# Moving the normalisation of x between the MLA layer and the second block from the Vector engine to the Scalar engine, with the Vector engine's order of work rearranged to match

A Trainium2 kernel in raw Bass, reviewed for correctness before it was run.

## The reference

~~~python
import jax, jax.numpy as jnp
from jax import lax
import numpy as np
D_MODEL = 2048
BATCH = 1
SEQ = 256
DEPTH = 2
CHUNK = 64
N_MIXERS = 2
N_A = (DEPTH + N_MIXERS - 1) // N_MIXERS
N_B = DEPTH // N_MIXERS
NORM_EPS = 1e-6
SGU_BLOCK = 128
SGU_WIDTH = 2 * D_MODEL
SGU_GROUPS = 16
SGU_GROUP_DIM = SGU_WIDTH // SGU_GROUPS
MLA_HEADS = 16
Q_LORA_RANK = 448
KV_LORA_RANK = 512
QK_NOPE_DIM = 128
QK_ROPE_DIM = 64
V_HEAD_DIM = 128
MLA_WIDTH = MLA_HEADS * V_HEAD_DIM
ROPE_THETA = 10000.0
Q_BLOCK = 128
def rms_norm(x, g):
    xf = x.astype(jnp.float32)
    y = xf * lax.rsqrt(jnp.mean(xf * xf, axis=-1, keepdims=True) + NORM_EPS)
    return (y * g.astype(jnp.float32)).astype(x.dtype)
def layer_norm(x, g):
    xf = x.astype(jnp.float32)
    mu = jnp.mean(xf, axis=-1, keepdims=True)
    var = jnp.mean(jnp.square(xf - mu), axis=-1, keepdims=True)
    return ((xf - mu) * lax.rsqrt(var + NORM_EPS) * g.astype(jnp.float32)).astype(x.dtype)
def apply_rope(x, cos, sin):
    xf = x.astype(jnp.float32)
    x1, x2 = jnp.split(xf, 2, axis=-1)
    return jnp.concatenate([x1 * cos - x2 * sin, x1 * sin + x2 * cos], axis=-1).astype(x.dtype)
def sgu_mixer(h, w_in, norm_g, w_s, b_s, w_out):
    B, S, _ = h.shape
    u, v, z = jnp.split(h @ w_in, 3, axis=-1)
    u = jax.nn.gelu(u, approximate=False)
    v = layer_norm(jax.nn.gelu(v, approximate=False), norm_g)
    t_chunk = jnp.arange(SGU_BLOCK) // CHUNK
    mask = (t_chunk[None, :] <= t_chunk[:, None]).astype(w_s.dtype)
    w = w_s * mask[None]
    vb = v.reshape(B, S // SGU_BLOCK, SGU_BLOCK, SGU_GROUPS, SGU_GROUP_DIM)
    vm = jnp.einsum('gts,bnsgc->bntgc', w, vb) + b_s.T[:, :, None]
    y = u * vm.reshape(B, S, SGU_WIDTH) * jax.nn.silu(z)
    return y @ w_out
def chunk_causal_attention(q_nope, q_rope, k_nope, k_rope, v):
    B, S, H, _ = q_nope.shape
    nqb = S // Q_BLOCK
    scale = (QK_NOPE_DIM + QK_ROPE_DIM) ** -0.5
    k_chunk = jnp.arange(S) // CHUNK
    def to_blocks(t):
        return jnp.moveaxis(t.reshape(B, nqb, Q_BLOCK, *t.shape[2:]), 1, 0)
    def one_block(args):
        idx, qn, qr = args
        s = (jnp.einsum('bqhd,bkhd->bhqk', qn, k_nope)
             + jnp.einsum('bqhd,bkd->bhqk', qr, k_rope)).astype(jnp.float32) * scale
        q_chunk = (idx * Q_BLOCK + jnp.arange(Q_BLOCK)) // CHUNK
        mask = k_chunk[None, :] <= q_chunk[:, None]
        p = jax.nn.softmax(jnp.where(mask, s, -1e30), axis=-1).astype(v.dtype)
        return jnp.einsum('bhqk,bkhd->bqhd', p, v)
    out = lax.map(one_block, (jnp.arange(nqb), to_blocks(q_nope), to_blocks(q_rope)))
    return jnp.moveaxis(out, 0, 1).reshape(B, S, H, V_HEAD_DIM)
def mla_mixer(h, w_in, q_norm_g, kv_norm_g, w_uq, w_ukv, w_out):
    B, S, _ = h.shape
    o1 = Q_LORA_RANK
    o2 = o1 + KV_LORA_RANK
    o3 = o2 + QK_ROPE_DIM
    cq, ckv, k_rope, z = jnp.split(h @ w_in, [o1, o2, o3], axis=-1)
    q = (rms_norm(cq, q_norm_g) @ w_uq).reshape(B, S, MLA_HEADS, QK_NOPE_DIM + QK_ROPE_DIM)
    kv = (rms_norm(ckv, kv_norm_g) @ w_ukv).reshape(B, S, MLA_HEADS, QK_NOPE_DIM + V_HEAD_DIM)
    q_nope, q_rope = q[..., :QK_NOPE_DIM], q[..., QK_NOPE_DIM:]
    k_nope, v = kv[..., :QK_NOPE_DIM], kv[..., QK_NOPE_DIM:]
    pos = jnp.arange(S, dtype=jnp.float32)
    inv_freq = ROPE_THETA ** (-jnp.arange(0, QK_ROPE_DIM, 2, dtype=jnp.float32) / QK_ROPE_DIM)
    ang = pos[:, None] * inv_freq[None, :]
    cos, sin = jnp.cos(ang), jnp.sin(ang)
    q_rope = apply_rope(q_rope, cos[:, None, :], sin[:, None, :])
    k_rope = apply_rope(k_rope, cos, sin)
    o = chunk_causal_attention(q_nope, q_rope, k_nope, k_rope, v)
    y = o.reshape(B, S, MLA_WIDTH) * jax.nn.silu(z)
    return y @ w_out
def first_inputs(seed: int = 0) -> dict:
    key = jax.random.key(seed)
    ks = jax.random.split(key, 17)
    f32 = jnp.float32
    D = D_MODEL
    def nrm(k, shape, s):
        return jax.random.normal(k, shape, f32) * s
    def gain(k, shape):
        return 1.0 + 0.05 * jax.random.normal(k, shape, f32)
    mla_in_cols = Q_LORA_RANK + KV_LORA_RANK + QK_ROPE_DIM + MLA_WIDTH
    return {
        'x': nrm(ks[0], (BATCH, SEQ, D), 1.0),
        'c': nrm(ks[1], (BATCH, D), 1.0),
        'ada_w': nrm(ks[2], (DEPTH, D, 3 * D), 0.5 * D ** -0.5),
        'ada_b': nrm(ks[3], (DEPTH, 3 * D), 0.01),
        'pre_g': gain(ks[4], (DEPTH, D)),
        'post_g': gain(ks[5], (DEPTH, D)),
        'sgu_w_in': nrm(ks[6], (N_A, D, 3 * SGU_WIDTH), D ** -0.5),
        'sgu_norm_g': gain(ks[7], (N_A, SGU_WIDTH)),
        'sgu_w_s': nrm(ks[8], (N_A, SGU_GROUPS, SGU_BLOCK, SGU_BLOCK), SGU_BLOCK ** -0.5),
        'sgu_b_s': gain(ks[9], (N_A, SGU_GROUPS, SGU_BLOCK)),
        'sgu_w_out': nrm(ks[10], (N_A, SGU_WIDTH, D), SGU_WIDTH ** -0.5),
        'mla_w_in': nrm(ks[11], (N_B, D, mla_in_cols), D ** -0.5),
        'mla_q_norm_g': gain(ks[12], (N_B, Q_LORA_RANK)),
        'mla_kv_norm_g': gain(ks[13], (N_B, KV_LORA_RANK)),
        'mla_w_uq': nrm(ks[14], (N_B, Q_LORA_RANK, MLA_HEADS * (QK_NOPE_DIM + QK_ROPE_DIM)), Q_LORA_RANK ** -0.5),
        'mla_w_ukv': nrm(ks[15], (N_B, KV_LORA_RANK, MLA_HEADS * (QK_NOPE_DIM + V_HEAD_DIM)), KV_LORA_RANK ** -0.5),
        'mla_w_out': nrm(ks[16], (N_B, MLA_WIDTH, D), MLA_WIDTH ** -0.5),
    }
def first_block(x, c, ada_w, ada_b, pre_g, post_g, sgu_w_in, sgu_norm_g, sgu_w_s, sgu_b_s, sgu_w_out,
              mla_w_in, mla_q_norm_g, mla_kv_norm_g, mla_w_uq, mla_w_ukv, mla_w_out):
    cond = jax.nn.silu(c)
    for i in range(DEPTH):
        mod = cond @ ada_w[i] + ada_b[i]
        shift, scale, gate = jnp.split(mod, 3, axis=-1)
        h = rms_norm(x, pre_g[i]) * (1 + scale[:, None, :]) + shift[:, None, :]
        j = i // N_MIXERS
        if i % N_MIXERS == 0:
            y = sgu_mixer(h, sgu_w_in[j], sgu_norm_g[j], sgu_w_s[j], sgu_b_s[j], sgu_w_out[j])
        else:
            y = mla_mixer(h, mla_w_in[j], mla_q_norm_g[j], mla_kv_norm_g[j], mla_w_uq[j], mla_w_ukv[j], mla_w_out[j])
        x = x + gate[:, None, :] * rms_norm(y, post_g[i])
    return x
DEPTH_2 = 1
HG_HEADS = 8
HG_KDIM = 128
HG_VDIM = 128
HG_QF = HG_HEADS * HG_KDIM
HG_WIDTH = HG_HEADS * HG_VDIM
HG_CHUNK = 64
AT_HEADS = 16
AT_KV_HEADS = 2
AT_HEAD_DIM = 64
AT_GROUP = AT_HEADS // AT_KV_HEADS
AT_WIDTH = AT_HEADS * AT_HEAD_DIM
AT_KV_WIDTH = AT_KV_HEADS * AT_HEAD_DIM
WINDOW = 128
BLOCK = 128
D_FF = 4 * D_MODEL
EPS = 1e-6
SPLIT_SIZES = (HG_QF, HG_QF, HG_WIDTH, HG_WIDTH, AT_WIDTH, AT_KV_WIDTH, AT_KV_WIDTH, D_MODEL, D_MODEL)
D_IN = sum(SPLIT_SIZES)
def rmsnorm(x, g):
    xf = x.astype(jnp.float32)
    y = xf * lax.rsqrt(jnp.mean(xf * xf, axis=-1, keepdims=True) + EPS)
    return (y * g.astype(jnp.float32)).astype(x.dtype)
def alibi_slopes(n):
    return jnp.asarray(2.0 ** (-8.0 * (np.arange(n, dtype=np.float32) + 1.0) / n), dtype=jnp.float32)
def hgrn2(q, f_logit, i, lb):
    bsz, t_len, _ = q.shape
    n_chunks = t_len // HG_CHUNK
    c = HG_CHUNK
    lb = lb.astype(jnp.float32)
    qf = jax.nn.silu(q.astype(jnp.float32))
    fg = lb + (1.0 - lb) * jax.nn.sigmoid(f_logit.astype(jnp.float32))
    kf = 1.0 - fg
    logf = jnp.log(fg)
    def chunks(a, d):
        return a.reshape(bsz, n_chunks, c, HG_HEADS, d).transpose(0, 1, 3, 2, 4)
    q_c = chunks(qf, HG_KDIM)
    k_c = chunks(kf, HG_KDIM)
    g_c = chunks(logf, HG_KDIM)
    v_c = chunks(i.astype(jnp.float32), HG_VDIM)
    cum = jnp.cumsum(g_c, axis=3)
    ref = cum[:, :, :, c // 2 - 1:c // 2]
    a = jnp.einsum('bnhck,bnhsk->bnhcs', q_c * jnp.exp(cum - ref), k_c * jnp.exp(ref - cum))
    causal = jnp.tril(jnp.ones((c, c), dtype=bool))
    a = jnp.where(causal, a, 0.0)
    o_intra = jnp.einsum('bnhcs,bnhsv->bnhcv', a, v_c)
    last = cum[:, :, :, -1:]
    q_out = q_c * jnp.exp(cum)
    k_state = k_c * jnp.exp(last - cum)
    decay_last = jnp.exp(last[:, :, :, 0, :])
    def step(state, xs):
        qo, ks, vs, dl = xs
        o = jnp.einsum('bhck,bhkv->bhcv', qo, state)
        state = dl[..., None] * state + jnp.einsum('bhck,bhcv->bhkv', ks, vs)
        return state, o
    xs = (jnp.moveaxis(q_out, 1, 0), jnp.moveaxis(k_state, 1, 0),
          jnp.moveaxis(v_c, 1, 0), jnp.moveaxis(decay_last, 1, 0))
    s0 = jnp.zeros((bsz, HG_HEADS, HG_KDIM, HG_VDIM), jnp.float32)
    _, o_inter = lax.scan(step, s0, xs)
    o = o_intra + jnp.moveaxis(o_inter, 0, 1)
    return o.transpose(0, 1, 3, 2, 4).reshape(bsz, t_len, HG_HEADS, HG_VDIM)
def swa_sinks(q, k, v, sinks):
    bsz, t_len = q.shape[0], q.shape[1]
    nb = t_len // BLOCK
    qb = q.reshape(bsz, nb, BLOCK, AT_KV_HEADS, AT_GROUP, AT_HEAD_DIM)
    pad = jnp.zeros((bsz, BLOCK, AT_KV_HEADS, AT_HEAD_DIM), k.dtype)
    def band(a):
        ap = jnp.concatenate([pad, a], axis=1).reshape(bsz, nb + 1, BLOCK, AT_KV_HEADS, AT_HEAD_DIM)
        return jnp.concatenate([ap[:, :-1], ap[:, 1:]], axis=2)
    kb = band(k)
    vb = band(v)
    scale = AT_HEAD_DIM ** -0.5
    s = jnp.einsum('bnqhgd,bnkhd->bnhgqk', qb, kb).astype(jnp.float32) * scale
    qi = jnp.arange(BLOCK)[:, None]
    kj = jnp.arange(2 * BLOCK)[None, :]
    dist = qi + BLOCK - kj
    in_band = (dist >= 0) & (dist < WINDOW)
    blk = jnp.arange(nb)[:, None, None]
    valid = in_band[None] & ((blk > 0) | (kj[None] >= BLOCK))
    slopes = alibi_slopes(AT_HEADS)
    bias = -slopes[:, None, None] * dist.astype(jnp.float32)[None]
    s = s + bias.reshape(AT_KV_HEADS, AT_GROUP, BLOCK, 2 * BLOCK)[None, None]
    s = jnp.where(valid[None, :, None, None], s, -jnp.inf)
    sink = sinks.astype(jnp.float32).reshape(AT_KV_HEADS, AT_GROUP)[None, None, :, :, None, None]
    m = jnp.maximum(jnp.max(s, axis=-1, keepdims=True), sink)
    p = jnp.exp(s - m)
    p = p / (jnp.sum(p, axis=-1, keepdims=True) + jnp.exp(sink - m))
    o = jnp.einsum('bnhgqk,bnkhd->bnqhgd', p.astype(v.dtype), vb)
    return o.reshape(bsz, t_len, AT_WIDTH)
def second_inputs(seed: int = 0) -> dict:
    key = jax.random.key(seed)
    ks = jax.random.split(key, 14)
    f32 = jnp.float32
    L = DEPTH_2
    return {
        "x": jax.random.normal(ks[0], (BATCH, SEQ, D_MODEL), f32),
        "norm_mix": 1.0 + 0.1 * jax.random.normal(ks[1], (L, D_MODEL), f32),
        "w_in": jax.random.normal(ks[2], (L, D_MODEL, D_IN), f32) * D_MODEL ** -0.5,
        "lb_logits": 0.5 * jax.random.normal(ks[3], (L, HG_QF), f32),
        "hg_norm": 1.0 + 0.1 * jax.random.normal(ks[4], (L, HG_VDIM), f32),
        "q_norm": 1.0 + 0.1 * jax.random.normal(ks[5], (L, AT_HEAD_DIM), f32),
        "k_norm": 1.0 + 0.1 * jax.random.normal(ks[6], (L, AT_HEAD_DIM), f32),
        "sinks": 0.5 * jax.random.normal(ks[7], (L, AT_HEADS), f32),
        "w_hg_out": jax.random.normal(ks[8], (L, HG_WIDTH, D_MODEL), f32) * HG_WIDTH ** -0.5,
        "w_at_out": jax.random.normal(ks[9], (L, AT_WIDTH, D_MODEL), f32) * AT_WIDTH ** -0.5,
        "w_out": jax.random.normal(ks[10], (L, D_MODEL, D_MODEL), f32) * D_MODEL ** -0.5,
        "norm_ffn": 1.0 + 0.1 * jax.random.normal(ks[11], (L, D_MODEL), f32),
        "w_up": jax.random.normal(ks[12], (L, D_MODEL, D_FF), f32) * D_MODEL ** -0.5,
        "w_down": jax.random.normal(ks[13], (L, D_FF, D_MODEL), f32) * (0.5 * D_FF ** -0.5),
    }
def second_block(x, norm_mix, w_in, lb_logits, hg_norm, q_norm, k_norm, sinks,
              w_hg_out, w_at_out, w_out, norm_ffn, w_up, w_down):
    bsz, t_len, _ = x.shape
    lbp = jax.nn.softmax(lb_logits.astype(jnp.float32), axis=0)
    lower_bounds = jnp.cumsum(lbp, axis=0) - lbp[0:1]
    offsets = [int(v) for v in np.cumsum(SPLIT_SIZES)[:-1]]
    for l in range(DEPTH_2):
        h = rmsnorm(x, norm_mix[l])
        z = h @ w_in[l]
        hq, hf, hi, hgate, aq, ak, av, g_hg, g_at = jnp.split(z, offsets, axis=-1)
        o_hg = hgrn2(hq, hf, hi, lower_bounds[l]).astype(x.dtype)
        o_hg = rmsnorm(o_hg, hg_norm[l]) * jax.nn.silu(hgate.reshape(bsz, t_len, HG_HEADS, HG_VDIM))
        y_hg = o_hg.reshape(bsz, t_len, HG_WIDTH) @ w_hg_out[l]
        qa = rmsnorm(aq.reshape(bsz, t_len, AT_HEADS, AT_HEAD_DIM), q_norm[l])
        ka = rmsnorm(ak.reshape(bsz, t_len, AT_KV_HEADS, AT_HEAD_DIM), k_norm[l])
        va = av.reshape(bsz, t_len, AT_KV_HEADS, AT_HEAD_DIM)
        y_at = swa_sinks(qa, ka, va, sinks[l]) @ w_at_out[l]
        mixed = jax.nn.sigmoid(g_hg) * y_hg + jax.nn.sigmoid(g_at) * y_at
        x = x + mixed @ w_out[l]
        h2 = rmsnorm(x, norm_ffn[l])
        x = x + jnp.square(jax.nn.relu(h2 @ w_up[l])) @ w_down[l]
    return x
def setup_inputs(seed=0):
    out = dict(first_inputs(seed))
    for name, value in second_inputs(seed + 1).items():
        if name != "x":
            out[name + "_2"] = value
    return out
def reference(
    x, c, ada_w, ada_b, pre_g, post_g, sgu_w_in, sgu_norm_g, sgu_w_s, sgu_b_s, sgu_w_out,
    mla_w_in, mla_q_norm_g, mla_kv_norm_g, mla_w_uq, mla_w_ukv, mla_w_out, norm_mix_2, w_in_2,
    lb_logits_2, hg_norm_2, q_norm_2, k_norm_2, sinks_2, w_hg_out_2, w_at_out_2, w_out_2,
    norm_ffn_2, w_up_2, w_down_2,
):
    x = first_block(
        x, c, ada_w, ada_b, pre_g, post_g, sgu_w_in, sgu_norm_g, sgu_w_s, sgu_b_s, sgu_w_out,
        mla_w_in, mla_q_norm_g, mla_kv_norm_g, mla_w_uq, mla_w_ukv, mla_w_out,
    )
    return second_block(
        x, norm_mix_2, w_in_2, lb_logits_2, hg_norm_2, q_norm_2, k_norm_2, sinks_2, w_hg_out_2,
        w_at_out_2, w_out_2, norm_ffn_2, w_up_2, w_down_2,
    )
_drawn_inputs = setup_inputs
def setup_inputs(seed=0):
    import zlib
    import numpy as np
    out = dict(_drawn_inputs(seed))
    spreads = {}
    factors = {'ada_b': 2.765,
     'sgu_norm_g': 5.411,
     'sgu_b_s': 4.506,
     'mla_q_norm_g': 7.779,
     'mla_kv_norm_g': 3.465,
     'q_norm_2': 3.831,
     'k_norm_2': 5.216,
     'sinks_2': 27.317}
    for name, (base, spread) in spreads.items():
        noise = np.random.default_rng([zlib.crc32(name.encode()), seed]).standard_normal(out[name].shape)
        drawn = base * np.exp(spread * noise) if base else spread * noise
        out[name] = __import__('jax').numpy.asarray(drawn.astype(out[name].dtype))
    for name, factor in factors.items():
        out[name] = (out[name] * factor).astype(out[name].dtype)
    return out
~~~

## The kernel before

This version passed the check below.

Parts that the change does not touch are left out, as marked.

~~~python
from collections import namedtuple
from contextlib import ExitStack, contextmanager
import concourse.bass as bass
import numpy as np
from concourse import mybir
ALU = mybir.AluOpType
ACT = mybir.ActivationFunctionType
F32 = mybir.dt.float32
F32R = mybir.dt.float32r
BF16 = mybir.dt.bfloat16
U32 = mybir.dt.uint32
AX = mybir.AxisListType.X
P = 128
T = 2
S = 256
D = 2048
KT = D // P
W2 = 4096
NB = 512
EPS = 1e-6
RAWS = 4
CHUNKS = 4
CW = 1024
AHEAD = 3
LAND = 96
MLA_SCALE = (128 + 64) ** -0.5
NEG = -1e30
QK_HEADS = ((16, 18), (0, 8), (8, 16))
C_ID, C_TRI, C_ROPE, C_MASK, C_DIST, C_SLOPE, C_SIN, C_EVEN, C_END = 0, 128, 256, 512, 896, 1280, 1296, 1552, 1554
A_C, A_PRE, A_POST, A_MIX, A_FFN, A_KVG, A_ROWS = 0, 16, 48, 80, 96, 112, 116
B_ADA, B_BS, B_QG, B_ROWS = 0, 96, 112, 116
# ... lines 32 to 73 left out
ADA_HEAD = 8
PHASES, PHASE_W, PHASE_A, LAST_A = 4, 12, 8, 4
GROUPS, LATE = 8, 4
GROUP_AFTER = {4: 1, 14: 2, 24: 3, 36: 4, 46: 5, 58: 6, 66: 7}
SUMMED_AFTER = (3, 4, 5, 6, 8, 9, 11, 12, 14, 15, 16, 17, 19, 20, 21, 22, 25, 26, 27, 28, 29, 30, 31, 32)
U_FIRST, U_LAST = 64, 80
FIRST = PHASES * PHASE_W
MIXED, HEADS_W = 128, 137
PARTIAL = 2 * 3 * PHASE_W
STAGED = PARTIAL + 2 * 59
BEFORE_FFN = STAGED - 8 * 8
LAST_BANKS = 0
SPATIAL = (0, 4, 1, 5, 2, 6, 3, 7)
HEADS = 16
HEADS_C = 2 * HEADS_W
# ... lines 89 to 102 left out
HEAD_CHUNKS = head_chunks()
# ... lines 104 to 106 left out
PIECES = ((0, 0), (0, 1), (1, 0), (1, 1), (0, 2), (1, 2), (0, 3), (1, 3))
PAIRS = tuple((t, p) for t in range(2) for p in range(4)) + tuple((t, p) for p in range(4, 8) for t in range(2))
TILE_PAIRS = tuple((t, p) for t in range(2) for p in range(8))
# ... lines 110 to 129 left out
OPENING = opening_chunks()
SPATIAL_AFTER = tuple(next(q for q, c in enumerate(OPENING) if c.turn == 2 * PHASE_W + j and c.ends) for j in range(0, 8, 2))
XT_BANKS = (3, 4, 2, 3, 4, 4, 4, 4)
# ... lines 133 to 143 left out
OPENING_SLABS = opening_slabs()
OPENING_RAW = {slab[1]: r for r, slab in enumerate(OPENING_SLABS) if slab[0] == "w"}
# ... lines 146 to 154 left out
FFN_UNITS = tuple(("out", 0, p) for p in range(2)) + tuple((kind, c - (kind == "down"), p) for c in range(4) for kind in ("up", "down")[:1 + (0 < c < 3)] for p in range(2)) + tuple(
    ("down", 2, p) for p in range(2)) + (("down", 3, 0),) + tuple(("last", 3, b) for b in range(2, 4))
PAIR_CHUNKS = (("a", 1), ("p", 0), ("a", 0), ("p", 1), ("a", 0), ("p", 2), ("a", 1), ("p", 3), ("b", 1), ("p", 4), ("b", 0), ("p", 5), ("a", 0),
               ("q", 0), ("q", 1), ("q", 2), ("q", 3), ("q", 4), ("q", 5))
PAIR_SLABS = ("a", "p0", "b", "p1", "p2", "q0", "q1", "q2")
BLOCK_CHUNKS = tuple(("d", k) for k in range(8))
BLOCK_SLABS = ("d0", "d1", "d2", "d3")
FFN_CHUNK = 550
PAIR = len(PAIR_CHUNKS)
MIX_BANKS = ((2, 3, 0, 1, 6), (0, 1, 2, 3, 6)) * 8 + ((6, 7, 0, 1, 2),)
TURN_AFTER = (6, 10, 14, 17)
# ... lines 166 to 190 left out
FFN_LOADS, FFN_PLACES = ffn_plan()
# ... lines 192 to 199 left out
LAST_READS = last_reads()
def build(nc, d, out):
    ctx = ExitStack()
    with ctx:
        def sb(name, shape, dt=F32):
            return ctx.enter_context(nc.sbuf_tensor(name, shape, dt))
        def sem(name):
            return ctx.enter_context(nc.semaphore(name))
# ... lines 208 to 214 left out
        gate_out = nc.dram_tensor("gate_out", (2, KT, P), F32, kind="Internal").ap()
# ... lines 216 to 229 left out
        a_hi = ctx.enter_context(nc.sbuf_tensor("a_hi", [P, KT, S], F32R, align_bytes=2 * CW))
        a_lo = ctx.enter_context(nc.sbuf_tensor("a_lo", [P, KT, S], F32R, align_bytes=2 * CW))
        hi = ctx.enter_context(nc.sbuf_tensor("hi", [P, CHUNKS, CW], F32R, align_bytes=2 * CW))
        lo = ctx.enter_context(nc.sbuf_tensor("lo", [P, CHUNKS, CW], F32R, align_bytes=2 * CW))
        x = sb("x", [P, T, D])
        v = sb("v", [P, T, W2])
        with nc.sbuf_tensor("y", [P, T, D], F32) as y:
            pass
        sum_hi = ctx.enter_context(nc.sbuf_tensor("sum_hi", [P, 2, 4, S], F32R))
        sum_lo = ctx.enter_context(nc.sbuf_tensor("sum_lo", [P, 2, 4, S], F32R))
# ... lines 240 to 243 left out
        with nc.sbuf_tensor("ws", [P, 16, P], F32) as ws, nc.sbuf_tensor("wt", [P, 16, P], F32) as wt, \
                nc.sbuf_tensor("gain", [P, W2], F32) as gain:
            xt = gain[:, :].rearrange("p (k s) -> p k s", k=KT)
        with ExitStack() as over:
            def ov(name, shape):
                return over.enter_context(nc.sbuf_tensor(name, shape, F32))
# ... lines 250 to 257 left out
            h_junk = over.enter_context(nc.sbuf_tensor("h_junk", [P, T, P], BF16))
# ... lines 259 to 265 left out
        b_hi = ctx.enter_context(nc.sbuf_tensor("b_hi", [P, KT, S], F32R, align_bytes=2 * CW))
        b_lo = ctx.enter_context(nc.sbuf_tensor("b_lo", [P, KT, S], F32R, align_bytes=2 * CW))
# ... lines 268 to 290 left out
        ps = ctx.enter_context(nc.psum_tensor("ps", [P, 8, NB], F32))
# ... lines 292 to 484 left out
        def hi_planned(act, q):
# ... lines 486 to 489 left out
            act.wait_ge(chunk_used, q + 1)
            nc.scalar.activation(by_rows(hi[:, q % CHUNKS, :]), raw_piece(place), ACT.Copy).then_inc(hi_ready, 1)
        def hi_next(act, n, ahead=AHEAD):
            q = n.chunk.base + ahead
# ... lines 494 to 502 left out
            nc.scalar.activation(hi[:, q % CHUNKS, 0:width], raw[:, r % RAWS, q % 2 * CW:q % 2 * CW + width],
                                 ACT.Copy).then_inc(hi_ready, 1)
        def act_steps(act, n, k, last=False):
            for s in range(k):
                if not last or s < k - AHEAD:
                    hi_next(act, n)
                n.chunk.base += 1
        def act_result(act, n, dst, func=ACT.Copy, aset=None, width=NB, normed=False):
            act.wait_ge(chunk_used, n.chunk.at(CHUNKS))
            if normed:
                act.wait_ge(n_rstd, n.nrm.base)
            for t in range(T):
                s = n.acc.base // 2 % 2 if aset is None else aset
                if dst is None:
                    act.wait_ge(stage_free, n.stg.at(t + 1))
                to = stage[:, t, :] if dst is None else dst(t)
                nc.scalar.activation(to, ps[:, 2 * s + t, 0:width], func, scale=rstd[:, t:t + 1] if normed else 1.0).then_inc(acc_free, 1)
            n.acc.base += 2
            if dst is None:
                n.stg.base += 2
        def mla_out(act, h):
            act.wait_ge(m_pv, 1 + h + 1)
            act.wait_ge(m_rcp, h + 1)
            for t in range(T):
                nc.scalar.activation(v[:, t, D + h * P:D + (h + 1) * P], ps[:, 5, t * P:(t + 1) * P], ACT.Copy,
                                     scale=m_rec[:, t:t + 1]).then_inc(m_out, 1)
        def act_pairs(act, n, n_turns, dst, func=ACT.Copy, raws=8, last=False):
            add = dict(raw=raws, chunk=16, acc=4, stg=0 if dst else 4)
            with turns(act, n, n_turns, **add) as i:
# ... lines 532 to 577 left out
        def act_squares(act, n, src, ready=None):
            for t in range(T):
                if ready is not None:
                    act.wait_ge(x_updated, ready + t + 1)
                one = src(t)
                if n.sq.base or t:
# ... lines 584 to 586 left out
        def act_root(act, n):
            act.wait_ge(n_var, n.nrm.base + 1)
            if n.nrm.base:
                act.wait_ge(n_rstd, n.nrm.base)
            nc.scalar.activation(sd[:, :], var[:, :], ACT.Sqrt).then_inc(n_sd, 1)
            n.nrm.base += 1
        def act_split(act, n, groups, dst, w=P, scale=None, modulated=False, fresh=False, bank=4):
            for g in range(groups):
                if modulated:
                    n.kept.base += 1
                    act.wait_ge(t_kept, n.kept.base)
                    source = tf[0:w, n.tg.base % 2, :]
                else:
                    act.wait_ge(t_turned, n.tg.base + 1)
                    source = ps[0:w, bank + n.tg.base % 2, :]
                if g == 0 and not fresh:
                    act.wait_ge(chunk_used, n.chunk.base + CHUNKS)
                if scale is None:
                    ins = nc.scalar.activation(dst[0:w, 2 * g:2 * g + 2, :], source.rearrange("p (k s) -> p k s", k=2), ACT.Copy)
                else:
                    for e in range(2):
                        ins = nc.scalar.activation(dst[0:w, 2 * g + e, :], source[:, e * S:(e + 1) * S], ACT.Copy, scale=scale(2 * g + e))
                ins.then_inc(t_hi, 1)
                n.tg.base += 1
        def act_tile_root(act, n, t):
            act.wait_ge(n_var, n.nrm.base + 1)
            act.wait_ge(n_rstd, n.nrm.base)
            nc.scalar.activation(sd[:, t:t + 1], var[:, t:t + 1], ACT.Sqrt).then_inc(n_sd, 1)
            n.nrm.base += 1
        def act_tile_square(act, n, t, s):
            act.wait_ge(block_sq, n.bsq.at(1))
            act.wait_ge(n_ss, n.sq.base)
            nc.scalar.activation(tile_junk[:, 0:NB], ps[:, 2 * s + t, :], ACT.Square, accum_out=bss[:, t, 3:4]).then_inc(block_sq, 1)
            n.bsq.base += 1
        def act_gated_square(act, t, b):
            nc.scalar.activation(gated_parts[:, 2 * b + t, :], y[:, t, b * NB:(b + 1) * NB], ACT.Square,
                                 accum_out=gx[:, t, 0, b:b + 1]).then_inc(gated_sq, 1)
        def act_block_gated(act, layer, b):
            act.wait_ge(y_gated, 6 * layer + 2 * b + 2)
            if layer:
                act.wait_ge(gated_sq, 8)
            for t in range(T):
                act_gated_square(act, t, b)
        def act_pair(act, n, i, t, p, layer, rounds_only=False):
            act.wait_ge(t_turned, n.tg.base + 1)
            to = slice(t * P, (t + 1) * P)
            for e in range(0 if rounds_only else 2):
                k, bank = 2 * p + e, ps[:, 4 + i % 4, e * P:(e + 1) * P]
                if layer is None:
                    ins = nc.scalar.activation(a_hi[:, k, to], bank, ACT.Copy, scale=va[:, A_MIX + k:A_MIX + k + 1])
                else:
                    if i >= 4 and e == 0:
                        act.wait_ge(t_lo, n.tg.base - 3)
                    ins = nc.scalar.activation(turned_x[:, i % 4, e, :], bank, ACT.Identity,
                                               bias=mod[:, layer, k:k + 1], scale=hscale[:, k:k + 1])
            if layer is not None:
                if not rounds_only:
                    ins.then_inc(t_kept, 1)
                n.kept.base += 1
                act.wait_ge(t_kept, n.kept.base)
                ins = nc.scalar.activation(a_hi[:, 2 * p:2 * p + 2, to], turned_x[:, i % 4, :, :], ACT.Copy)
            ins.then_inc(t_hi, 1)
            n.tg.base += 1
        def act_mixed_pair(act, n, up=None, between=None, late=None):
            place = FFN_PLACES[n.chunk.base]
            first = n.chunk.base
            def relu(t, second):
                one = v[:, t, up + second * NB:up + (second + 1) * NB]
                nc.scalar.activation(one, one, ACT.Relu, scale=rstd[:, t:t + 1]).then_inc(up_relu, 1)
            for s in range(PAIR):
                hi_next(act, n)
                n.chunk.base += 1
                if s == 1 and late:
                    late()
                if s == 2:
                    act.wait_ge(chunk_used, CHUNKS + first + 1)
                    act.wait_ge(acc_free, n.acc.at(4))
                    nc.scalar.activation(first_kept, ps[:, MIX_BANKS[place.pair][0], :], ACT.Copy).then_inc(p1_kept, 1)
                if up is not None and s in (13, 14):
                    act.wait_ge(acc_free, n.acc.at(s - 8))
                    act.wait_ge(n_rstd, n.nrm.base)
                    relu(s - 13, 0)
                if between and s in between:
# ... lines 670 to 678 left out
        def act_sums(act, k, x_set):
            act.wait_ge(x_mixed, k)
            nc.scalar.activation(sum_hi[:, x_set, :, :], sums, ACT.Copy).then_inc(x_mixed_hi, 1)
        @block.scalar
        def _(act):
# ... lines 684 to 690 left out
            act_root(act, n)
            act.wait_ge(n_rstd, n.nrm.base)
            for c0, c1 in ((0, NB), (NB, D)):
                for t in range(T):
                    ins = nc.scalar.activation(y[:, t, c0:c1], x[:, t, c0:c1], ACT.Copy, scale=rstd[:, t:t + 1])
                ins.then_inc(n_out, 1)
            def x_turned(g):
                act.wait_ge(t_turned, g + 1)
                nc.scalar.activation(xt[:, 2 * g:2 * g + 2, :], ps[:, XT_BANKS[g], :].rearrange("p (k s) -> p k s", k=2), ACT.Copy).then_inc(xt_kept, 1)
            def modulated(g):
                act.wait_ge(scales, g + 1)
                if g >= 2:
                    act.wait_ge(t_lo, g - 1)
                for k in range(2 * g, 2 * g + 2):
                    ins = nc.scalar.activation(tf[:, g % 2, k % 2 * S:(k % 2 + 1) * S], xt[:, k, :], ACT.Identity,
                                               bias=mod[:, 0, k:k + 1], scale=hscale[:, k:k + 1])
                ins.then_inc(t_kept, 1)
                act_split(act, n, 1, a_hi[:, 2 * g:2 * g + 2, :], modulated=True, fresh=True)
            def scaled(k):
# ... lines 710 to 712 left out
                for t in range(T):
                    piece = v[:, t, g * NB:(g + 1) * NB]
                    nc.scalar.activation(piece, piece, ACT.Identity, bias=nmr[:, t:t + 1], scale=rstd[:, t:t + 1]).then_inc(ln_scaled, 1)
            def gelu(j):
                for t in range(T):
# ... lines 718 to 778 left out
            act_pairs(act, n, 2, None, ACT.Silu, raws=12)
            act_blocks_turning(act, n, a_hi, ACT.Copy, lambda b, t: y[:, t, b * NB:(b + 1) * NB], evicted=3)
            for b, banks in enumerate((0, 2, 0)):
                act_steps(act, n, 6 if b else 8)
# ... lines 783 to 827 left out
            act_steps(act, n, 6)
            act_split(act, n, 2, b_hi[:, 4:8, :], scale=lambda k: va[:, A_KVG + k:A_KVG + k + 1], fresh=True)
            act_steps(act, n, 2)
            act_result(act, n, lambda t: v[:, t, D:D + 448], width=448)
# ... lines 832 to 836 left out
            def keys_kept():
                act.wait_ge(chunk_used, n.chunk.base + 1 + CHUNKS)
                for e in range(2):
                    nc.scalar.activation(m_kn[:, e * NB:(e + 1) * NB], ps[:, e, :], ACT.Copy).then_inc(m_kn_kept, 1)
            def values_kept(g):
                act.wait_ge(m_pv, 1 + 4 * g)
                for t in range(T):
                    nc.scalar.activation(m_v[:, t, :], ps[:, t, :], ACT.Copy).then_inc(m_v_kept, 1)
            def query_kept():
                nc.scalar.activation(m_qn, ps[:, 4, 0:S], ACT.Copy).then_inc(m_qn_kept, 1)
            def exped(h):
                act.wait_ge(m_maxed, h + 1)
# ... lines 849 to 857 left out
            act_steps(act, n, 1)
            act_split(act, n, 2, b_hi, 112, scale=lambda k: vb[0:112, B_QG + k:B_QG + k + 1], fresh=True)
            act_steps(act, n, 2)
            act.wait_ge(chunk_used, n.chunk.base + CHUNKS)
# ... lines 862 to 888 left out
                    gates_kept(h // 4)
                    act_steps(act, n, 2)
            act_steps(act, n, 1)
            n.chunk.base -= 1
            gates_kept(3)
            n.chunk.base += 1
            act_steps(act, n, 2)
            mla_out(act, HEADS - 1)
            act_steps(act, n, 1)
            place = turned_place(12)
            act_split(act, n, 1, b_hi[:, place:place + 2, :], fresh=True)
            act_steps(act, n, 1)
            act_split(act, n, 1, b_hi[:, place + 2:place + 4, :], fresh=True)
            act_steps(act, n, 3)
            act_block_squared(act, n, 0)
            for b in range(1, 3):
                act_steps(act, n, 4)
                if b == 1:
                    act.wait_ge(lb_diff, 1)
                    nc.scalar.activation(oml, oml, ACT.Exp).then_inc(lb_exp, 1)
                act_steps(act, n, 4)
                act_block_squared(act, n, b)
                act_block_gated(act, 1, b - 1)
            nc.scalar.activation(early[:, :], ones[:, :], ACT.Sqrt)
            act_steps(act, n, 5)
            act_block_gated(act, 1, 2)
            banks = n.acc.base // 2 % 2
            act.wait_ge(half_done, 2)
            act_tile_square(act, n, 0, banks)
            act_tile_root(act, n, 0)
            act.wait_ge(acc_free, n.acc.base + 5)
            act_gated_square(act, 0, 3)
            act_tile_root(act, n, 0)
            act_steps(act, n, 1)
            pairs = lambda *which: [act_pair(act, n, i, *TILE_PAIRS[i], None) for i in which]
            pairs(0)
            act.wait_ge(chunk_used, n.chunk.base + 2 + CHUNKS)
            act_tile_square(act, n, 1, banks)
            act_tile_root(act, n, 1)
            pairs(1)
            act.wait_ge(acc_free, n.acc.base + 6)
            act_gated_square(act, 1, 3)
            n.acc.base += 2
            act_steps(act, n, 1)
            pairs(2, 3)
            act_tile_root(act, n, 1)
            pairs(4, 5)
            act_steps(act, n, 2)
            pairs(6, 7, 8, 9, 10, 11)
            act_steps(act, n, 1)
            pairs(12, 13)
            act_steps(act, n, 1)
            pairs(14, 15)
            act_steps(act, n, 1)
            def head_roots(k):
                h0, h1 = QK_HEADS[k]
                act.wait_ge(q_ss, k + 1)
                nc.scalar.activation(nrm[:, 1, :, h0:h1], nrm[:, 0, :, h0:h1], ACT.Sqrt).then_inc(q_sd, 1)
            act_result(act, n, lambda t: y[:, t, 2 * NB:2 * NB + 256], width=256)
            for g in range(2):
                act_steps(act, n, 4)
                head_roots(g)
                act_steps(act, n, 2)
                act_steps(act, n, 2)
                act_result(act, n, lambda t: y[:, t, g * NB:(g + 1) * NB])
            def mixed_turn(half, i, first=False, last=False):
                act_steps(act, n, 2)
                act.wait_ge(w_maxed, n.swa.at(1))
                for e in range(2):
                    for t in range(T):
                        c0, c1 = (0, P) if t == 0 else (P, 3 * P)
                        nc.scalar.activation(swa_s[:, e, c0:c1], swa_s[:, e, c0:c1], ACT.Exp, bias=w_nm[:, e, t:t + 1],
                                             accum_out=w_sum[:, e, t:t + 1])
                for e in range(2):
                    ins = nc.scalar.activation(w_es[:, e, :], w_nm[:, e, :], ACT.Exp,
                                               bias=rows[:, bass.ds(i * 2 + (256 + 8 * half + e), 1)])
                ins.then_inc(w_exped, 1)
                act_steps(act, n, 6)
                act.wait_ge(w_pv, n.swa.at(1))
                nc.scalar.activation(y[:, half, bass.ds(i * S + 1024, S)], ps[:, 6, 0:S], ACT.Copy).then_inc(w_out, 1)
                n.swa.base += 1
                act.wait_ge(chunk_used, n.chunk.at(CHUNKS))
# ... lines 971 to 975 left out
                nc.scalar.activation(h_gate[:, :, :], part(3), ACT.Silu).then_inc(h_in, 1)
                nc.scalar.activation(h_v[:, :, :], part(2), ACT.Copy).then_inc(acc_free, 2)
                n.acc.base += 2
                act.wait_ge(h_fg, n.hg.at(1))
                nc.scalar.activation(h_g[:, :, :], h_f[:, :, :], ACT.Ln).then_inc(h_log, 1)
                act_steps(act, n, 2)
                act.wait_ge(h_turned, n.hg.at(1))
                nc.scalar.activation(h_cum[:, :], ps[:, 5, 0:S], ACT.Copy).then_inc(h_cumk, 1)
                act.wait_ge(h_diff, n.hg.at(1))
                nc.scalar.activation(h_e[:, 0, :], h_d[:, 0, :], ACT.Exp).then_inc(h_exp, 1)
                nc.scalar.activation(h_e[:, 1, :], h_d[:, 0, :], ACT.Exp, scale=-1.0).then_inc(h_exp, 1)
                nc.scalar.activation(h_e[:, 2, :], h_cum[:, :], ACT.Exp).then_inc(h_exp, 1)
                nc.scalar.activation(h_e[:, 3, :], h_d[:, 1, :], ACT.Exp, scale=-1.0).then_inc(h_exp, 1)
                act_steps(act, n, 3)
                act.wait_ge(h_amm, n.hg.at(1))
                nc.scalar.activation(h_kt[:, :, :], ps[:, 7, 0:S].rearrange("p (t c) -> p t c", t=T), ACT.Copy).then_inc(h_ktk, 1)
                act_steps(act, n, 2)
                act.wait_ge(h_om, n.hg.at(1))
# ... lines 994 to 1012 left out
            def attended(g):
                source = y[:, (g - 4) // 2, 1024 + g % 2 * NB:1024 + (g % 2 + 1) * NB]
                act.wait_ge(w_out, 1 + 8)
                nc.scalar.activation(b_hi[:, 2 * g:2 * g + 2, :], source.rearrange("p (k s) -> p k s", k=2), ACT.Copy).then_inc(t_hi, 1)
                n.tg.base += 1
            act.sem_inc(t_turned, 4)
            mixed = lambda g: act_split(act, n, 1, a_hi[:, 2 * g:2 * g + 2, :], fresh=True)
            gained = lambda g: act_split(act, n, 1, b_hi[:, 2 * g:2 * g + 2, :], fresh=True,
                                         scale=lambda k: va[:, A_FFN + 2 * g + k:A_FFN + 2 * g + k + 1])
            for b in range(4):
                for g in range(4):
# ... lines 1024 to 1163 left out
        def dve_root(dve, n, width):
            nc.vector.tensor_scalar(var[:, :], ss[:, :], 1.0 / width, EPS, ALU.mult, ALU.add).then_inc(n_var, 1)
            dve.wait_ge(n_sd, n.nrm.base + 1)
            nc.vector.reciprocal(rstd[:, :], sd[:, :]).then_inc(n_rstd, 1)
            n.nrm.base += 1
            dve.wait_ge(n_rstd, n.nrm.base)
        def dve_norm(dve, n, width):
            n.sq.base += 2
            dve.wait_ge(n_ss, n.sq.base)
            dve_root(dve, n, width)
        def blocks_norm(dve, n):
# ... lines 1175 to 1177 left out
            dve_root(dve, n, D)
        def dve_split(dve, n, groups, hi_to, lo_to, w=P, scale=None, bank0=4):
            for g in range(groups):
                dve.wait_ge(t_hi, n.tg.base + 1)
# ... lines 1182 to 1191 left out
                n.tg.base += 1
        def dve_split_modulated(dve, n, groups, hi_to, lo_to, scale, shift):
            def rest(g):
                dve.wait_ge(t_hi, g + 1)
# ... lines 1196 to 1223 left out
        def norm_x(dve, n):
            dve_norm(dve, n, D)
            for t in range(T):
                nc.vector.tensor_scalar(y[:, t, :], x[:, t, :], rstd[:, t:t + 1], None, ALU.mult).then_inc(n_out, 1)
        def dve_blocks_turning(dve, n, hi_to, lo_to, ada=None):
            for b in range(4):
# ... lines 1230 to 1242 left out
        def layer_out(dve, n, layer):
            blocks_norm(dve, n)
            for t in range(T):
                dve.wait_ge(y_gated, 8 * layer + 5 + t)
                nc.vector.scalar_tensor_tensor(out=x[:, t, :], in0=y[:, t, :], scalar=rstd[:, t:t + 1], in1=x[:, t, :],
                                               op0=ALU.mult, op1=ALU.add).then_inc(x_updated, 1)
        def dve_tile_ss(dve, n, t, squares):
            then(dve, n, nc.vector.tensor_reduce(ss[:, t:t + 1], squares[:, t:t + 1, :], AX, ALU.add))
            nc.vector.tensor_scalar(var[:, t:t + 1], ss[:, t:t + 1], 1.0 / D, EPS, ALU.mult, ALU.add).then_inc(n_var, 1)
        def dve_tile_rstd(dve, n, t, to=rstd):
            dve.wait_ge(n_sd, n.nrm.base + 1)
            nc.vector.reciprocal(to[:, t:t + 1], sd[:, t:t + 1]).then_inc(n_rstd, 1)
            n.nrm.base += 1
            dve.wait_ge(n_rstd, n.nrm.base)
        def dve_crossed(dve, t, b):
            at = slice(b * NB, (b + 1) * NB)
# ... lines 1259 to 1278 left out
        def dve_x_update(dve, t, b):
            at = slice(b * NB, (b + 1) * NB)
            nc.vector.scalar_tensor_tensor(out=x[:, t, at], in0=y[:, t, at], scalar=rgate[:, t:t + 1], in1=x[:, t, at],
                                           op0=ALU.mult, op1=ALU.add).then_inc(x_updated, 1)
        def dve_x_normal(dve, t, b, updated):
            dve.wait_ge(x_updated, updated)
            at = slice(b * NB, (b + 1) * NB)
            nc.vector.tensor_scalar(y[:, t, at], x[:, t, at], rstd[:, t:t + 1], None, ALU.mult).then_inc(n_out, 1)
        def dve_modulated(dve, n, i, t, p, layer, ahead):
            dve.wait_ge(t_turned, n.tg.base + ahead + 1)
# ... lines 1289 to 1358 left out
        def _(dve):
# ... lines 1360 to 1368 left out
            def first_rstd():
                dve.wait_ge(n_sd, n.nrm.base + 1)
                nc.vector.reciprocal(rstd[:, :], sd[:, :]).then_inc(n_rstd, 1)
                n.nrm.base += 1
            ada_sum(dve, n, 0, acc, early)
# ... lines 1374 to 1404 left out
            def end_of_block(j):
# ... lines 1406 to 1415 left out
                if j == 10:
                    dve.wait_ge(n_sd, n.nrm.base + 1)
                    nc.vector.reciprocal(rstd[:, :], sd[:, :]).then_inc(n_rstd, 1)
                    n.nrm.base += 1
                    dve.wait_ge(n_rstd, n.nrm.base)
                    nc.vector.scalar_tensor_tensor(out=nmr[:, :], in0=agg[:, :].rearrange("p (t k) -> p t k", k=2)[:, :, 0], scalar=-1.0,
                                                   in1=rstd[:, :], op0=ALU.mult, op1=ALU.mult).then_inc(centred, 1)
            ready = {c + 3 - (c == 4): g for c, g in GROUP_AFTER.items()}
            last_ends = {q: c.block for q, c in enumerate(OPENING) if c.ends and c.turn >= 3 * PHASE_W}
# ... lines 1425 to 1550 left out
            for i in range(4, 16):
                dve_pair(dve, n, i, *PAIRS[i], 1)
                if i in (4, 5, 6, 7):
                    dve_x_normal(dve, *PIECES[i], i + 1)
                if i in (9, 11, 13):
                    dve_steps(dve, n, 1)
# ... lines 1557 to 1561 left out
            for t in range(T):
                nc.vector.tensor_scalar(ckv[t], ckv[t], rstd[:, t:t + 1], None, ALU.mult).then_inc(c_ready, 1)
            dve_steps(dve, n, 6)
            dve_split(dve, n, 2, b_hi[:, 4:8, :], b_lo[:, 4:8, :], scale=lambda k: va[:, A_KVG + k:A_KVG + k + 1])
            dve_steps(dve, n, 2)
            n.acc.base += 2
            dve_steps(dve, n, 1)
            dve_norm(dve, n, 448)
            for t in range(T):
                nc.vector.tensor_scalar(cq[t], cq[t], rstd[:, t:t + 1], None, ALU.mult).then_inc(c_ready, 1)
            dve_steps(dve, n, 1)
            def rotate(bank, c0, to, signal):
# ... lines 1574 to 1605 left out
            ada_due()
            dve_split(dve, n, 2, b_hi, b_lo, 112, scale=lambda k: vb[0:112, B_QG + k:B_QG + k + 1])
            for k in range(4):
                dve_steps(dve, n, 1)
# ... lines 1610 to 1666 left out
            dve_steps(dve, n, 3)
            dve.wait_ge(rows_landed, 80)
            then(dve, n, nc.vector.tensor_scalar(rows[:, 128:192], rows[:, 128:192], 0.125, None, ALU.mult))
            nc.vector.tensor_tensor(oml, lb, lb, ALU.subtract).then_inc(lb_diff, 1)
            dve_steps(dve, n, 5)
            dve.wait_ge(lb_exp, 1)
            for k in range(4):
                piece = slice(k * S, (k + 1) * S)
                then(dve, n, nc.vector.reciprocal(lb[:, piece], oml[:, piece]))
                dve_steps(dve, n, 1)
            then(dve, n, nc.vector.tensor_tensor(oml, oml, lb, ALU.mult))
            dve_steps(dve, n, 1)
            then(dve, n, nc.vector.tensor_tensor(lb, oml, oml, ALU.subtract))
            dve_steps(dve, n, 1)
            nc.vector.tensor_scalar(oml, lb, -1.0, 1.0, ALU.mult, ALU.add).then_inc(lb_ready, 1)
            dve_steps(dve, n, 4)
            dve_block_crossed(dve, 1, 0)
            dve_block_crossed(dve, 1, 1)
            dve_steps(dve, n, 4)
            dve_block_crossed(dve, 1, 2)
            banks = (n.acc.base + 6) // 2 % 2
            n.acc.base += 6
            n.bsq.base += 7
            dve.wait_ge(block_sq, 2 + n.bsq.base)
            dve_tile_ss(dve, n, 0, bss)
            dve_tile_gated(dve, 1, 0, banks, 1)
            dve_tile_rstd(dve, n, 0, rgate)
            dve.wait_ge(acc_free, n.acc.base + 5)
            dve_crossed(dve, 0, 3)
            dve_tile_next(dve, n, 1, 0)
            dve_x_update(dve, 0, 0)
            dve_x_update(dve, 0, 1)
            dve_tile_rstd(dve, n, 0)
            dve_x_normal(dve, 0, 0, 9)
            dve_x_normal(dve, 0, 1, 10)
            dve_x_update(dve, 0, 2)
            dve_x_update(dve, 0, 3)
            dve_x_normal(dve, 0, 2, 11)
            pairs = lambda *which: [dve_pair(dve, n, i, *TILE_PAIRS[i], None) for i in which]
            pairs(0)
            dve_x_normal(dve, 0, 3, 12)
            n.bsq.base += 1
            dve.wait_ge(block_sq, 2 + n.bsq.base)
            dve_tile_ss(dve, n, 1, bss)
            dve_steps(dve, n, 1)
            pairs(1)
            dve_tile_gated(dve, 1, 1, banks, 1)
            dve_tile_rstd(dve, n, 1, rgate)
            dve.wait_ge(acc_free, n.acc.base + 6)
            dve_crossed(dve, 1, 3)
            pairs(2, 3)
            dve_tile_next(dve, n, 1, 1)
            dve_steps(dve, n, 1)
            dve_x_update(dve, 1, 0)
            dve_x_update(dve, 1, 1)
            dve_tile_rstd(dve, n, 1)
            n.acc.base += 2
            pairs(4, 5)
            dve_x_normal(dve, 1, 0, 13)
            dve_x_normal(dve, 1, 1, 14)
            dve_x_update(dve, 1, 2)
            dve_x_update(dve, 1, 3)
            dve_steps(dve, n, 1)
            dve_x_normal(dve, 1, 2, 15)
            dve_x_normal(dve, 1, 3, 16)
            dve_steps(dve, n, 1)
            pairs(6, 7, 8, 9, 10, 11, 12, 13)
            dve_steps(dve, n, 1)
            pairs(14, 15)
            dve_steps(dve, n, 2)
            def head_squares(k, evicted=None):
                h0, h1 = QK_HEADS[k]
                dve.wait_ge(acc_free, n.acc.base + 4 if evicted is None else evicted)
                sq = v[:, :, W2 - NB:W2 - NB + 64 * (h1 - h0)]
                then(dve, n, nc.vector.tensor_tensor(sq, y[:, :, 64 * h0:64 * h1], y[:, :, 64 * h0:64 * h1], ALU.mult))
                for t in range(T):
                    ins = nc.vector.tensor_reduce(nrm[:, 0, t, h0:h1], sq[:, t, :].rearrange("p (h c) -> p h c", c=64), AX, ALU.add)
                then(dve, n, ins)
                nc.vector.tensor_scalar(nrm[:, 0, :, h0:h1], nrm[:, 0, :, h0:h1], 1.0 / 64, EPS, ALU.mult, ALU.add).then_inc(q_ss, 1)
            def head_norms(k):
                h0, h1 = QK_HEADS[k]
                dve.wait_ge(q_sd, k + 1)
                then(dve, n, nc.vector.reciprocal(nrm[:, 2, :, h0:h1], nrm[:, 1, :, h0:h1]))
                for t in range(T):
                    yh = y[:, t, 64 * h0:64 * h1].rearrange("p (h c) -> p h c", c=64)
                    ins = nc.vector.tensor_tensor(yh, yh, nrm[:, 2, t, h0:h1].unsqueeze(2).broadcast_to([P, h1 - h0, 64]), ALU.mult)
                then(dve, n, ins)
                for t in range(T):
                    yh = y[:, t, 64 * h0:64 * h1].rearrange("p (h c) -> p h c", c=64)
                    if k:
                        ins = nc.vector.tensor_tensor(yh, yh, rows[:, 128:192].unsqueeze(1).broadcast_to([P, 8, 64]), ALU.mult)
                    else:
                        for e in range(2):
                            nc.vector.tensor_tensor(kdup[:, t, :, e * 64:(e + 1) * 64], yh,
                                                    rows[:, 192:256].unsqueeze(1).broadcast_to([P, 2, 64]), ALU.mult)
                        ins = nc.vector.tensor_copy(v_at[:, t, :], y[:, t, 1152:1280])
                ins.then_inc(q_normed, 1)
            def heads_kept(first, last):
                for g in range(first, last):
# ... lines 1766 to 1877 left out
            gained = lambda g: dve_split(dve, n, 1, b_hi[:, 2 * g:2 * g + 2, :], b_lo[:, 2 * g:2 * g + 2, :],
                                         scale=lambda k: va[:, A_FFN + 2 * g + k:A_FFN + 2 * g + k + 1])
            for b in range(4):
                if b:
# ... lines 1882 to 2236 left out
        def pe_pair(pe, n, i, t, p, normal, free, freed):
            pe.wait_ge(n_out, normal)
            if i >= 4:
                pe.wait_ge(free, freed + i - 3)
# ... lines 2241 to 2253 left out
        def _(pe):
            n = Counts()
            mm = nc.tensor.matmul
            A, B = (a_hi, a_lo), (b_hi, b_lo)
# ... lines 2258 to 2270 left out
            def unread(bank, k):
                for _ in range(k):
                    mm(ps[:, bank, 0:P], ident, ident, start=True, stop=True)
            pe.wait_ge(n_out, 1)
            x_turned(0)
            x_turned(1)
            pe.wait_ge(n_out, 2)
            x_turned(2)
            pe_ada(pe, n)
# ... lines 2280 to 2633 left out
INPUTS = ["x", "c", "ada_w", "ada_b", "pre_g", "post_g", "sgu_w_in", "sgu_norm_g", "sgu_w_s", "sgu_b_s", "sgu_w_out",
# ... lines 2635 to 2637 left out
def kernel(**inputs):
# ... lines 2639 to 2645 left out
    for name, a in arrays.items():
        d[name[3:]] = nc.dram_tensor(name, a.shape, mybir.dt.from_np(a.dtype), kind="ExternalInput").ap()
    out = nc.dram_tensor("out", (1, S, D), F32, kind="ExternalOutput").ap()
# ... lines 2649 to 2652 left out
~~~

## The change

At the hand-over from the MLA layer to the second block, each 512-column piece of `x` is multiplied by the per-row `rstd` into `y`, which TensorE then transposes into the operand of `w_in_2`. The change takes those eight multiplications off the busy Vector engine and runs them on the Scalar engine as Copy activations with `rstd` as the scale, through a new helper `act_x_normal`. Each one waits for the reciprocal and for the update of its own piece, then signals `n_out` as before. With the products gone, the Vector engine finishes all `x` updates of tile 1 before it turns to pairs 4 and 5.

~~~diff
--- before.py
+++ after.py
@@ -626,8 +626,13 @@
             if layer:
                 act.wait_ge(gated_sq, 8)
             for t in range(T):
                 act_gated_square(act, t, b)
+        def act_x_normal(act, n, t, b, updated):
+            at = slice(b * NB, (b + 1) * NB)
+            act.wait_ge(n_rstd, n.nrm.base)
+            act.wait_ge(x_updated, updated)
+            nc.scalar.activation(y[:, t, at], x[:, t, at], ACT.Copy, scale=rstd[:, t:t + 1]).then_inc(n_out, 1)
         def act_pair(act, n, i, t, p, layer, rounds_only=False):
             act.wait_ge(t_turned, n.tg.base + 1)
             to = slice(t * P, (t + 1) * P)
             for e in range(0 if rounds_only else 2):
@@ -918,8 +923,10 @@
             act_tile_root(act, n, 0)
             act.wait_ge(acc_free, n.acc.base + 5)
             act_gated_square(act, 0, 3)
             act_tile_root(act, n, 0)
+            for b in range(4):
+                act_x_normal(act, n, 0, b, 9 + b)
             act_steps(act, n, 1)
             pairs = lambda *which: [act_pair(act, n, i, *TILE_PAIRS[i], None) for i in which]
             pairs(0)
             act.wait_ge(chunk_used, n.chunk.base + 2 + CHUNKS)
@@ -931,8 +938,10 @@
             n.acc.base += 2
             act_steps(act, n, 1)
             pairs(2, 3)
             act_tile_root(act, n, 1)
+            for b in range(4):
+                act_x_normal(act, n, 1, b, 13 + b)
             pairs(4, 5)
             act_steps(act, n, 2)
             pairs(6, 7, 8, 9, 10, 11)
             act_steps(act, n, 1)
@@ -1696,16 +1705,12 @@
             dve_tile_next(dve, n, 1, 0)
             dve_x_update(dve, 0, 0)
             dve_x_update(dve, 0, 1)
             dve_tile_rstd(dve, n, 0)
-            dve_x_normal(dve, 0, 0, 9)
-            dve_x_normal(dve, 0, 1, 10)
             dve_x_update(dve, 0, 2)
             dve_x_update(dve, 0, 3)
-            dve_x_normal(dve, 0, 2, 11)
             pairs = lambda *which: [dve_pair(dve, n, i, *TILE_PAIRS[i], None) for i in which]
             pairs(0)
-            dve_x_normal(dve, 0, 3, 12)
             n.bsq.base += 1
             dve.wait_ge(block_sq, 2 + n.bsq.base)
             dve_tile_ss(dve, n, 1, bss)
             dve_steps(dve, n, 1)
@@ -1720,17 +1725,12 @@
             dve_x_update(dve, 1, 0)
             dve_x_update(dve, 1, 1)
             dve_tile_rstd(dve, n, 1)
             n.acc.base += 2
-            pairs(4, 5)
-            dve_x_normal(dve, 1, 0, 13)
-            dve_x_normal(dve, 1, 1, 14)
             dve_x_update(dve, 1, 2)
             dve_x_update(dve, 1, 3)
-            dve_steps(dve, n, 1)
-            dve_x_normal(dve, 1, 2, 15)
-            dve_x_normal(dve, 1, 3, 16)
-            dve_steps(dve, n, 1)
+            pairs(4, 5)
+            dve_steps(dve, n, 2)
             pairs(6, 7, 8, 9, 10, 11, 12, 13)
             dve_steps(dve, n, 1)
             pairs(14, 15)
             dve_steps(dve, n, 2)
~~~

## The check

The check is the build for the chip, then a run in the instruction-level simulator with its race detector on. The run must end, and the outputs must be finite and agree with the reference within bounds. The ways it can end:

A. it passes
B. a data race: two accesses to the same memory (SBUF, PSUM or DRAM) that nothing orders, a PSUM bank conflict among them
C. a semaphore race: a wait that different increments can meet, or an increment or clear that is not ordered with a wait and can change what the wait sees
D. deadlock or hang: instructions wait on each other for ever, whether the build finds the cycle, the simulator stops, or the run times out
E. NaN or inf turns up in an output or on the way
F. wrong values: finite, but they differ from the reference by more than the check allows
G. a read of memory that was never written or still holds another tile's data, or an access out of bounds
H. the build refuses the kernel: no space, an operand or instruction that the hardware rules do not allow, or a check of the builder such as low-precision accumulation
I. the chip stops the program with an error

## The review, before the run

**`y`, write after read.** The gated `y` of a piece is read by `dve_crossed` and `dve_x_update` on VectorE and by `act_gated_square` on ScalarE. The new write waits on `act.wait_ge(x_updated, updated)`. Layer 0 leaves the count at 8 (`PIECES`, `i + 1`). The updates then run (0,0) to (0,3) as 9 to 12 and (1,0) to (1,3) as 13 to 16. The calls pass `9 + b` and `13 + b`, so each wait names its own piece. The squares come earlier in ScalarE's order and feed the variance behind the same root. Safe.

**`y`, read by TensorE.** `pe_pair` waits on `n_out`. The opening gives 2 and layer 0 gives 8, so these eight are 11 to 18. They come in the same tile-major order as before, which suits `TILE_PAIRS`. Only the incrementing engine changes. VectorE's eighth increment, the tenth in all, precedes its ninth `x_updated`, on which ScalarE waits before its first new increment, so the two sources are ordered.

**`rstd`.** After the second `act_tile_root(act, n, 0)`, with N the count before the sequence, `n.nrm.base` is N+2. `dve_tile_rstd(dve, n, 0)` supplies exactly that; N+1 was the reciprocal into `rgate`. For tile 1 the wait is N+4, again the one that writes `rstd`. While ScalarE reads column 0, VectorE may write only column 1. The next write of column 0 belongs to a later norm, whose reciprocal follows a later ScalarE square root through `n_sd`.

**`x`.** ScalarE's read follows the update of that piece. The next write is in the second block's output, behind many `t_hi` waits on later ScalarE work. The removed VectorE self-waits on `x_updated` are replaced transitively by those waits.

**Deadlock, tile 0.** ScalarE now blocks until `x_updated` is 12, before its next `act_steps(act, n, 1)`. VectorE's route there is `dve_tile_next`, two updates, the reciprocal (its square root is already issued) and two more updates. None needs a later ScalarE instruction. TensorE's last MLA block needs chunks 0 to 7, and at step 5 with `AHEAD = 3` ScalarE has staged them all.

**Deadlock, tile 1.** This place deserves the least trust. ScalarE blocks until 16, ahead of `pairs(4, 5)`. In the old VectorE order the updates for 15 and 16 came after `pairs(4, 5)`, and that would have been a cycle, because `dve_pair` waits for `t_hi` from ScalarE's pair. The change moves `dve_x_update(dve, 1, 2)` and `(1, 3)` ahead of `pairs(4, 5)`, which removes it. The remaining `dve_steps(dve, n, 1)` before update 13 stages chunk 9 of the count from that block's start. ScalarE staged its high half in the step before `pairs(2, 3)`. The gated square and the root of tile 1 are also already issued. No cycle.

**Step counts.** From that point ScalarE takes 1+1+2+1+1+1 = 7 steps. VectorE takes 1+1+2+1+2 = 7, where the 2 replaces 1+1. `n.acc.base`, `n.bsq.base` and `n.nrm.base` advance as before; `dve_x_normal` moved no counter.

**PSUM.** The new instructions touch SBUF only. The reuse of banks 4 to 7 by pairs still goes through the explicit wait on `free`. The first four pairs lean on `n_out`, whose ScalarE source carries VectorE's progress up to the reciprocal.

**Aliases.** `sum_hi` is allocated after `y` is released and may share its bytes, but its use comes after these transposes.

**Numerics and legality.** A Copy with a `[P, 1]` scale from `rstd` into fp32 `y` is already used in the opening. The Trainium skill, "ScalarE: Activation LUTs", gives one fp32 multiply-add for the scale and puts copy in every table set. The result agrees with the VectorE product.

Chances: A 0.90, B 0.03, C 0.015, D 0.03, E 0.003, F 0.012, G 0.003, H 0.005, I 0.002.

Forecast: A

## The result

The version passed the check. It also gave the right result on a Trainium2 chip.

## An earlier try

An earlier version of this change deadlocked:

~~~text
DeadlockException: Deadlock detected!
simulate(): machine quiescent with 19 timeline(s) still parked — deadlock:
  core 0 I-10525: parked on SemWait { wait: SyncWait { sync_type: semaphore, id: 192, ant_name: Some("q_turned"), wait_mode: sem_ge_imm, wait_value: Some(1), wait_reg: None }, receive_overhead_ns: 35 }
  core 0 I-10528: parked on DeviceAcquire { device: Engine { engine: Pool, component: WAIT_STAGE }, role: OTHER, parts: DeviceParts { mask: 65535, mode: 0 } }
  core 0 I-17129: parked on SemWait { wait: SyncWait { sync_type: semaphore, id: 129, ant_name: Some("t_lo"), wait_mode: sem_ge_imm, wait_value: Some(58), wait_reg: None }, receive_overhead_ns: 12 }
  core 0 I-3401: parked on SemWait { wait: SyncWait { sync_type: semaphore, id: 144, ant_name: Some("x_updated"), wait_mode: sem_ge_imm, wait_value: Some(15), wait_reg: None }, receive_overhead_ns: 8 }
  core 0 I-3403: parked on DeviceAcquire { device: Engine { engine: Activation, component: WAIT_STAGE }, role: OTHER, parts: DeviceParts { mask: 65535, mode: 0 } }
[cut]
~~~

From that version to this one:

~~~diff
--- before.py
+++ after.py
@@ -1720,23 +1720,22 @@
             dve.wait_ge(acc_free, n.acc.base + 6)
             dve_crossed(dve, 1, 3)
             pairs(2, 3)
             dve_tile_next(dve, n, 1, 1)
             dve_steps(dve, n, 1)
             dve_x_update(dve, 1, 0)
             dve_x_update(dve, 1, 1)
             dve_tile_rstd(dve, n, 1)
             n.acc.base += 2
-            pairs(4, 5)
             dve_x_update(dve, 1, 2)
             dve_x_update(dve, 1, 3)
-            dve_steps(dve, n, 1)
-            dve_steps(dve, n, 1)
+            pairs(4, 5)
+            dve_steps(dve, n, 2)
             pairs(6, 7, 8, 9, 10, 11, 12, 13)
             dve_steps(dve, n, 1)
             pairs(14, 15)
             dve_steps(dve, n, 2)
             def head_squares(k, evicted=None):
                 h0, h1 = QK_HEADS[k]
                 dve.wait_ge(acc_free, n.acc.base + 4 if evicted is None else evicted)
                 sq = v[:, :, W2 - NB:W2 - NB + 64 * (h1 - h0)]
                 then(dve, n, nc.vector.tensor_tensor(sq, y[:, :, 64 * h0:64 * h1], y[:, :, 64 * h0:64 * h1], ALU.mult))
~~~

## Which parts matter

Each of these was run through the same check:

- the change without its part at lines 922 to 922 (from `act_steps(act, n, 1)`) of the kernel before: deadlocked ("DeadlockException: Deadlock detected! / simulate(): machine quiescent with 33 timeline(s) still parked — deadlock: /   core 0 I-10513: parked on SemWait { wait: SyncWait { sync_type: semaphore, id: 192, ant_name: Some("q_turned"), wait_mode: sem_ge_imm, wait_value: Some(1), wait_reg: None }, receive_overhead_ns: 35 }")
- the change without its part at lines 935 to 935 (from `pairs(4, 5)`) of the kernel before: deadlocked ("DeadlockException: Deadlock detected! / simulate(): machine quiescent with 26 timeline(s) still parked — deadlock: /   core 0 I-10513: parked on SemWait { wait: SyncWait { sync_type: semaphore, id: 192, ant_name: Some("q_turned"), wait_mode: sem_ge_imm, wait_value: Some(1), wait_reg: None }, receive_overhead_ns: 35 }")

## Why

**Order on VectorE for tile 1 decides the result.** In code order, ScalarE runs `act_tile_root(act, n, 1)`, then `act_x_normal(act, n, 1, b, 13 + b)` for b = 0 to 3, then `pairs(4, 5)`. The four calls wait for `x_updated` at 13, 14, 15 and 16.

VectorE now runs updates (1,0) and (1,1), the reciprocal, `dve_x_update(dve, 1, 2)`, `dve_x_update(dve, 1, 3)`, and only then `pairs(4, 5)`. All four increments therefore come before VectorE needs anything that ScalarE does after its four products.

The earlier try shows the slip. There, VectorE had `pairs(4, 5)` between the reciprocal and the updates (1,2) and (1,3). The waiter is ScalarE at b = 2, where 13 + 2 = 15, with its own `pairs(4, 5)` behind it. The holder of 15 is VectorE's update (1,2), which stood behind VectorE's `pairs(4, 5)`. ScalarE waits for that update, VectorE's pairs wait for the high halves from ScalarE's pairs, and neither moves.

The log agrees: I-3401 is parked on `x_updated` with `wait_value: Some(15)`, so 13 and 14 had been met. I-3403, parked on the wait stage of `engine: Activation`, places this on ScalarE, and VectorE's own 15-wait had been removed. The move of the updates is the only real difference from that version, since two single steps and one `dve_steps(dve, n, 2)` should amount to the same thing (the body of `dve_steps` is not printed). The wait inside `dve_pair` is not printed. `dve_split` shows its like, `dve.wait_ge(t_hi, n.tg.base + 1)`.

**Tile 0.** ScalarE waits for 9 to 12 before `pairs(0)`. VectorE issues all four updates before its own `pairs(0)`. The removed `dve_x_normal(dve, 0, 3, 12)` used to follow `pairs(0)`, but its update did not, so no update had to move here.

**The signal to TensorE.** `pe.wait_ge(n_out, normal)` in `pe_pair` still needs one increment per piece. VectorE no longer gives them, so the two new loops are their only source.

Both left-out runs deadlocked. Without the tile 0 loop, ScalarE goes on to `pairs(0)` and waits for `t_turned`, while TensorE lacks the increment that lets it turn that pair. Without the tile 1 loop, four increments are missing for the pairs of tile 1. The one parked line printed for each run names only `q_turned`, so this account comes from the code.

**`rstd`.** `act.wait_ge(n_rstd, n.nrm.base)` stands after two roots per tile. With N the count before, tile 0 waits for N + 2 and tile 1 for N + 4. N + 1 and N + 3 are the reciprocals into `rgate`. Placing the call after the first root would let the `rgate` reciprocal satisfy this wait (not run).

**`x` and `y`.** The update of each piece reads old `y` and writes `x`. `act.wait_ge(x_updated, updated)` puts the new read of `x` and the new write of `y` after it. For b = 2 or 3, an argument one too low would let the product start before its own update (not run). The race detector was on and reported nothing.

**Step counts.** From the first single step on, ScalarE takes 1+1+2+1+1+1 = 7 and VectorE 1+1+2+1+2 = 7. A missing step would shift later chunk counts (not run).

**Not settled.** The bodies of `dve_pair`, `dve_tile_next` and `dve_steps` are left out, so the claim that they add no wait that closes a cycle rests on the pass. No timing is shown, so whether the move saves time is open.

## On a chip

A simulator pass alone leaves open whether real engine timing gives the same values; here a run on a Trainium2 chip also gave the right result, as the result states. Speed remains open: the Trainium skill, "ScalarE: Activation LUTs", gives about 0.83 ns per element and about 93 ns more for a `[128,1]` scale operand, but no time for this kernel is shown.

## The review in hindsight

The forecast was right. The step that decided it was the comparison of the two engines' orders for tile 1: "In the old VectorE order the updates for 15 and 16 came after `pairs(4, 5)`, and that would have been a cycle". The earlier try had that order for these calls and stopped with a wait for `x_updated` at 15, the first of the two values named.

The review then closed the suspicion with the moved lines `dve_x_update(dve, 1, 2)` and `dve_x_update(dve, 1, 3)`, and checked the one step still standing before update 13. Its count of `n_out` as 11 to 18 also fits the left-out runs, in which missing increments led to deadlock.

The staging count for "chunk 9" and the claim about `dve_tile_next` rest on code that is not printed. The pass supports both without testing either alone.

## What to carry to other kernels

When work moves from one engine to another, the new engine's queue stops at each of the new waits, and everything behind them stops too. For each of these waits, list the increments that it needs and check that the old engine issues all of them before its first wait, direct or through a third engine, on anything the new engine does behind that wait; in the earlier try two updates behind one `pairs(4, 5)` were enough to deadlock. Count the signals that the moved instructions used to give as well: leaving out either group of four here left the kernel waiting for ever.
